# Two transformer layers with sequence mixers and a sparse mixture of experts

A Trainium2 kernel in Tile, and a series of changes to it. Each change is traced through the code, then its result is given.

The kernel runs two layers over 512 tokens, held as four tiles of 128 rows; each layer mixes the sequence and then sends the tokens through 64 experts and a shared expert. `blocks()` lists 36 blocks of 128 token slots, eight with one place and 28 with two, and a loop over them gathers rows by indirect DMA from GpSimd, transposes them on TensorE, applies the expert in `widen`, `turn_back` and `narrow`, and adds the result to `self.x` in `combine`. Expert weights arrive by DMA from `nc.sync` in thirteen buffers that `eslot` takes in turn: three of the ring, four of tag `w2`, four of the tags `whi` and `wlo` that `split` also uses, and two of tag `wx`. The scheduler derives all semaphores from the reads and writes of tiles, and a tile gets a slot of its tag only when one of that tag's slots is free. A runtime loop in `extra` handles experts with more tokens than their slots.

## The inputs

The reference program's inputs, by name, type and shape:

~~~text
x: float32 [1, 512, 1024]
c: float32 [1, 1024]
rpe_bias: float32 [32, 4]
ada_w: float32 [2, 1024, 6144]
ada_b: float32 [2, 6144]
ln_mix_g: float32 [2, 1024]
ln_mix_b: float32 [2, 1024]
ln_ffn_g: float32 [2, 1024]
ln_ffn_b: float32 [2, 1024]
ev_w_in: float32 [1, 1024, 3088]
ev_gk_w2: float32 [1, 16, 256]
ev_gk_b: float32 [1, 256]
ev_norm: float32 [1, 128]
ev_w_out: float32 [1, 1024, 1024]
od_w_in: float32 [1, 1024, 4112]
od_conv_w: float32 [1, 4, 3072]
od_a_log: float32 [1, 8]
od_dt_bias: float32 [1, 8]
od_norm: float32 [1, 128]
od_w_out: float32 [1, 1024, 1024]
moe_router_w: float32 [2, 1024, 64]
moe_router_b: float32 [2, 64]
moe_w_gate: float32 [2, 64, 1024, 256]
moe_w_up: float32 [2, 64, 1024, 256]
moe_w_down: float32 [2, 64, 256, 1024]
sh_w_gate: float32 [2, 1024, 256]
sh_w_up: float32 [2, 1024, 256]
sh_w_down: float32 [2, 256, 1024]
~~~

## The kernel

This version passes the check below. Parts that the changes do not touch are left out, as marked.

~~~python
import math
from contextlib import ExitStack
import numpy as np
import concourse.bass as bass
import concourse.tile as tile
from concourse import mybir
from concourse.bass import ds
F32 = mybir.dt.float32
FR = mybir.dt.float32r
BF = mybir.dt.bfloat16
I32 = mybir.dt.int32
AF = mybir.ActivationFunctionType
OP = mybir.AluOpType
PSUM = bass.MemoryType.PSUM
P = 128
D = 1024
KT = 8
S = 512
TT = 4
HD = 128
E = 64
TOPK = 6
FE = 256
CAP = 128
SINGLE = 2
NXG = 3
FULL = 6
WIDTHS = ((12, 96), (16, 64))
NW2 = 4
NX = 2
LANES = 64
ALPHA = float(4 ** 0.25)
LN_EPS = 1e-5
NORM_EPS = 1e-6
BIG = 1e30
TOP = 3e38
NT4 = 15
OOB = 4096.0
ALONE = SINGLE + FULL
def blocks():
    alone = [((k, 0, P),) for k in range(ALONE)]
    pairs, k = [], ALONE
    for n, w in WIDTHS:
        pairs += [((k + 2 * j, 0, w), (k + 2 * j + 1, w, P - w)) for j in range(n)]
        k += 2 * n
    out = alone[:SINGLE]
    for j, a in enumerate(alone[SINGLE:] + [None]):
        m = len(pairs) // (FULL + 1)
        out += pairs[j * m:(j + 1) * m] + [a] if a else pairs[j * m:]
    return out
BLOCKS = blocks()
SPE = (mybir.EngineType.SP,)
def const_array():
# ... lines 54 to 83 left out
    cols["onehot"] = onehot[:, ::-1]
    at, parts, n = {}, [], 0
    for k, v in cols.items():
        at[k] = (n, n + v.shape[1])
        n += v.shape[1]
        parts.append(np.asarray(v, np.float32))
    return np.ascontiguousarray(np.concatenate(parts, 1)), at
def side(*parts):
    live = [[s[0] if s else 0.0, 1.0 / n, k, g] for k, (g, n, *s) in enumerate(parts)]
    while live:
        p = min(live)
        if next(p[3], live) is live:
            live.remove(p)
        else:
            yield
        p[0] += p[1]
def merge(*parts):
    for _ in side(*parts):
        pass
class Kernel:
    def __init__(self, ctx, tc, d, tap=None, upto=99):
        self.ctx, self.tc, self.nc, self.d = ctx, tc, tc.nc, d
        self.tap = tap or (lambda *a: None)
        self.upto = upto
    def pool(self, name, bufs=1, ctx=None, **kw):
        return (ctx or self.ctx).enter_context(self.tc.tile_pool(name=name, bufs=bufs, reuse_waits="tile", **kw))
    def setup(self):
# ... lines 111 to 120 left out
        self.call = self.cp.tile([P, n], F32, name="call")
        c8 = self.cp.tile([P, KT], F32, name="c8")
# ... lines 123 to 126 left out
        self.cact = self.cp.tile([P, KT], F32, name="cact")
        nc.scalar.activation(self.cact, c8, AF.Silu)
        self.mhalf = self.cp.tile([P, 16], F32, name="mhalf")
        nc.vector.memset(self.mhalf, -0.5)
        self.lncol = self.cp.tile([P, 4, 2, KT], F32, name="lncol")
        self.abcol = self.cp.tile([P, 2, 6, KT], F32, name="abcol")
        self.mod = self.cp.tile([P, 2, 6, KT], F32, name="mod")
    def columns(self):
        nc, d = self.nc, self.d
        self.supper_b = self.cp.tile([P, P], BF, name="supper_b")
        self.ones_b = self.cp.tile([P, P], BF, name="ones_b")
        self.ident_b = self.cp.tile([P, P], BF, name="ident_b")
        self.upper_b = self.cp.tile([P, P], BF, name="upper_b")
# ... lines 140 to 142 left out
        rows = self.wk("rows").rearrange("p (a b) -> p a b", b=P)
        for k, n in enumerate(("ln_mix_g", "ln_mix_b", "ln_ffn_g", "ln_ffn_b")):
            nc.scalar.dma_start(rows[16 * k:16 * k + 16, 0, :], d[n].rearrange("l (k p) -> (l k) p", p=P))
        nc.scalar.dma_start(rows[:96, 1, :], d["ada_b"].rearrange("l (k p) -> (l k) p", p=P))
# ... lines 147 to 151 left out
    PB = {"mm": 3, "tr": 3, "sm": 2}
    def ptile(self, tag, dt=F32, n=512):
        return self.ps.tile([P, n], dt, tag=tag, name="ps_" + tag, bufs=self.PB[tag])
    def wk(self, name):
        return self.small.tile([P, 512], F32, tag="wk2", name=name, bufs=5)
    NRING = 3
    def slot(self):
        return self.ring.tile([P, 2048], F32, tag="w", name="wslot", bufs=self.NRING)
    def slab(self, src, c0, n):
        t = self.slot()
        v = t[:, :KT * n].rearrange("p (k c) -> p k c", k=KT)
        self.nc.sync.dma_start(v, src.rearrange("(p k) c -> p k c", k=KT)[:, :, c0:c0 + n])
        return v
    def split(self, v, eng=None):
        nc = self.nc
        _, k, n = v.shape
        hi = self.ws.tile([P, k, n], FR, tag="whi", name="whi", bufs=2, padded_shape=[P, k, 2048 // k])
        lo = self.ws.tile([P, k, n], FR, tag="wlo", name="wlo", bufs=2, padded_shape=[P, k, 2048 // k])
        nc.scalar.activation(hi, v, AF.Copy)
        (eng or nc.vector).tensor_sub(lo, v, hi.bitcast(F32))
        return hi, lo
    def mm3(self, out, pairs):
        n = len(pairs)
        for i, ((ah, al), (bh, bl)) in enumerate(pairs):
            self.nc.tensor.matmul(out, ah, bh, start=(i == 0), stop=False)
            self.nc.tensor.matmul(out, ah, bl, start=False, stop=False)
            self.nc.tensor.matmul(out, al, bh, start=False, stop=(i == n - 1))
    def rsqrt(self, out, in_, mul, add):
        n = in_.shape[-1]
        t = self.small.tile([P, 32], F32, tag="rs", name="rs", bufs=4)
        self.nc.vector.tensor_scalar(t[:, :n], in_, mul, add, op0=OP.mult, op1=OP.add)
        self.nc.gpsimd.tensor_tensor(out, t[:, :n], self.mhalf[:, :n], op=OP.pow)
    def ada_slabs(self, l, g, pool, ends, slot=None, acc=None):
        nc = self.nc
        new = acc is None
        if new:
            acc = pool.tile([P, 2048], F32, tag="acc", name="acc", bufs=1)
        src = self.d["ada_w"][l].rearrange("(p k) c -> p k c", k=KT)
        def item(k):
            w = slot(k) if slot else self.slot()
            nc.sync.dma_start(w, src[:, k, 2048 * g:2048 * g + 2048])
            if new and k == 0:
                nc.vector.tensor_scalar(acc, w, self.cact[:, 0:1], None, op0=OP.mult)
            else:
                nc.vector.scalar_tensor_tensor(acc, w, self.cact[:, k:k + 1], acc, op0=OP.mult, op1=OP.add)
        return [lambda k=k: item(k) for k in range(KT)] + [lambda: ends(acc)]
# ... lines 198 to 210 left out
    def row(self, out, col):
        for h in range(2):
            pt = self.ptile("tr")
            for k in range(4):
                kk = 4 * h + k
                self.nc.tensor.transpose(pt[:, k * P:(k + 1) * P], col[:, kk:kk + 1].to_broadcast([P, P]),
                                         self.ident)
            self.nc.scalar.activation(out[:, h * 512:(h + 1) * 512], pt, AF.Copy)
    def rows_here(self, new, which, l):
        t = []
        for k in range(2):
            t.append(new("lnrow"))
            self.row(t[k], self.lncol[:, 2 * which + k, l, :])
        return t
    def rows_next(self, new, which, l, nxt):
# ... lines 226 to 228 left out
        cg = self.small.tile([P, 2, KT], F32, tag="cg", name="cg", bufs=2)
# ... lines 230 to 233 left out
        for k in range(2):
            t.append(new("lnrow"))
            self.row(t[k], cg[:, k])
        return t
    def ln_stats(self, x):
        nc = self.nc
        st = self.small.tile([P, 2, 6], F32, tag="bn", name="bn", bufs=4)
        for k in range(2):
            nc.vector.bn_stats(st[:, k], x[:, k * 512:(k + 1) * 512])
        mv = self.small.tile([P, 4], F32, tag="mv", name="mv", bufs=4)
        nc.vector.bn_aggr(mv[:, 0:2], st.rearrange("p a b -> p (a b)"))
        self.rsqrt(mv[:, 2:3], mv[:, 1:2], 1.0, LN_EPS)
        return mv
    def ln_next(self, x, mv, rows, h):
        nc = self.nc
        nc.vector.scalar_tensor_tensor(h, x, mv[:, 0:1], rows[0], op0=OP.subtract, op1=OP.mult)
        nc.vector.scalar_tensor_tensor(h, h, mv[:, 2:3], rows[1], op0=OP.mult, op1=OP.add)
    def ln_shift(self, mv):
        self.nc.vector.scalar_tensor_tensor(mv[:, 3:4], mv[:, 0:1], -1.0, mv[:, 2:3], op0=OP.mult, op1=OP.mult)
    def ln_here(self, x, mv, rows, eng, eng2):
        self.nc.scalar.activation(x, x, AF.Identity, bias=mv[:, 3:4], scale=mv[:, 2:3])
        eng.tensor_mul(x, x, rows[0])
        eng2.tensor_add(x, x, rows[1])
    def new_hT(self):
        hi = self.hTp.tile([P, KT, S], FR, tag="hTh", name="hTh", bufs=1)
        lo = self.hTp.tile([P, KT, S], FR, tag="hTl", name="hTl", bufs=1)
        return hi, lo
# ... lines 261 to 272 left out
    def project_T(self, out, hT, w, c0):
        self.mm3(out, [((w[0][:, k, c0:c0 + P], w[1][:, k, c0:c0 + P]), (hT[0][:, k, :], hT[1][:, k, :]))
                       for k in range(KT)])
    def project(self, out, hT, t, w):
        s = slice(t * P, (t + 1) * P)
        self.mm3(out, [((hT[0][:, k, s], hT[1][:, k, s]), (w[0][:, k, :], w[1][:, k, :]))
                       for k in range(KT)])
    def out_project(self, mixed, w_out, grow, xsrc, fill):
# ... lines 281 to 285 left out
        for t in range(TT):
            x = self.x4.tile([P, D], F32, tag="x", name="x", bufs=TT)
# ... lines 288 to 301 left out
    def new_mixed(self):
        return [self.x4.tile([P, D], F32, tag="x", name="mixed", bufs=TT) for _ in range(TT)]
    def mixer0(self, hT, t4, fill):
# ... lines 305 to 307 left out
        new = lambda n, sh: t4.tile(sh, F32, tag="t4", name=n)
        G = {}
        def slab(c0):
            w = self.first.pop(c0, None) or self.split(self.slab(w_in, c0, 256), nc.gpsimd)
            fill()
            return w
        def tokens(dst, c0):
            w = slab(c0)
            for t in range(TT):
                pt = self.ptile("mm")
                self.project(pt[:, :256], hT, t, w)
                nc.scalar.activation(dst[:, t], pt[:, :256], AF.Copy)
                yield
# ... lines 321 to 442 left out
        def biases():
            rb = self.small.tile([33, 4], F32, name="rb")
# ... lines 445 to 465 left out
        def attention(hp):
            units = [(t, j) for t in range(TT) for j in range(2)]
            A = {}
# ... lines 469 to 479 left out
        def out_gates():
            onorm = t4.tile([P, P], F32, tag="onorm", name="onorm", bufs=1)
# ... lines 482 to 491 left out
        def gla_v():
            for g in range(2):
                yield from tokens(gv[g], 2048 + 256 * g)
# ... lines 495 to 504 left out
    def gates(self, gg, hT, w, onorm):
        nc = self.nc
        for t in range(TT):
            pt = self.ptile("mm")
            self.project(pt[:, :256], hT, t, w)
            nc.scalar.activation(gg[:, t], pt[:, :256], AF.Copy)
            yield
        self.gates_end(gg, onorm)
    def gates_end(self, gg, onorm):
        nc = self.nc
        nc.scalar.activation(gg, gg, AF.Silu)
        gv = gg.rearrange("p t (a b) -> p (t a) b", b=P)
        nc.gpsimd.tensor_mul(gv, gv, onorm[:, None, :].to_broadcast([P, 8, P]))
    def rms_gate(self, mixed, c0, gate, a):
        nc = self.nc
        ss = self.small.tile([P, 2 * TT], F32, tag="ss", name="ss", bufs=3)
# ... lines 521 to 528 left out
    def scores(self, bias, q, k, j, t):
# ... lines 530 to 534 left out
        st = self.small.tile([P, 4], F32, tag="st", name="st", bufs=4)
# ... lines 536 to 541 left out
    def weigh(self, A, t):
        nc = self.nc
        n = P * (t + 1)
        pT = self.ptile("tr")
        for m in range(t + 1):
            nc.tensor.transpose(pT[:, m * P:(m + 1) * P], A["sc"][:, m * P:(m + 1) * P], self.ident)
        A["pS"] = self.wk("pS")
        nc.scalar.activation(A["pS"][:, :n], pT[:, :n], AF.Copy)
    def values(self, mixed, A, v, h, t):
        nc, j = self.nc, h % 2
        po = self.ptile("sm")
        for m in range(t + 1):
            nc.tensor.matmul(po[:, :P], A["pS"][:, m * P:(m + 1) * P], v[:, m, j * P:(j + 1) * P],
                             start=(m == 0), stop=(m == t))
        nc.scalar.activation(mixed[t][:, h * P:(h + 1) * P], po[:, :P], AF.Copy, scale=A["st"][:, 3:4])
    def mixer1(self, hT, t4, st, gate, onorm, cr, hp):
        nc, d = self.nc, self.d
        w_in = d["od_w_in"][0]
        G = {"hT": hT, "t4": t4, "st": st, "w_in": w_in, "mixed": self.new_mixed()}
        pt = self.ptile("sm")
        nc.tensor.transpose(pt[:, :96], cr[:96, :P], self.ident[:96, :96])
        cw = G["cw"] = st.tile([P, 4, 24], F32, name="cw")
# ... lines 564 to 576 left out
        beta = G["beta"] = st.tile([P, TT, 8], F32, name="beta")
# ... lines 578 to 580 left out
        a = st.tile([P, TT, 8], F32, name="araw")
        sp = st.tile([P, TT, 8], F32, name="sp")
        g = st.tile([P, TT, 8], F32, name="gdec")
# ... lines 584 to 594 left out
        gc = G["gc"] = st.tile([P, TT, 8], F32, name="gc")
        eg = st.tile([P, 3, TT, 8], F32, name="eg")
# ... lines 597 to 602 left out
        def rms(i):
            for j in range(2):
                self.rms_gate(G["mixed"], (2 * i + j) * P, pr[i]["gate"], j)
        def ahead(i):
            if i < 4:
                new = (self.gdn_gate(G, pr[1]), 4) if i == 0 else (iter(()), 1)
                yield from side((self.gdn_n(G, pr[i]), 7), (self.gdn_b(G, pr[i]), 2), new)
            if i > 1:
                rms(i - 2)
                yield
            more = self.gdn_kq(G, pr[i + 1]) if i < 3 else self.gdn_gate(G, pr[i - 1])
            if i < 4:
                yield from side((self.gdn_inv16(G, pr[i]), 4), (more, 4))
            else:
                yield from more
# ... lines 618 to 636 left out
    def conv_silu(self, out, pt, cw, ct):
        nc = self.nc
        a = self.wk("conv")
        nc.vector.tensor_scalar(a, pt, cw[:, 3, ct:ct + 1], None, op0=OP.mult)
        for s in range(1, 4):
            nc.vector.scalar_tensor_tensor(a[:, s:], pt[:, :S - s], cw[:, 3 - s, ct:ct + 1], a[:, s:],
                                           op0=OP.mult, op1=OP.add)
        nc.scalar.activation(out, a, AF.Silu)
    def gdn_kq(self, G, p):
        nc, hT, t4 = self.nc, G["hT"], G["t4"]
        hg = p["hg"]
        new = lambda n, sh: t4.tile(sh, F32, tag=n, name=n, bufs=2)
# ... lines 649 to 658 left out
    def gdn_n(self, G, p):
# ... lines 660 to 662 left out
        new = lambda n, sh: t4.tile(sh, F32, tag=n, name=n, bufs=2)
        kn = p["kn"] = new("kn", [P, TT, 2, P])
        rs = st.tile([P, 16], F32, tag="rsn", name="rsn", bufs=2)
        t = st.tile([P, 16], F32, tag="rst", name="rst", bufs=2)
# ... lines 667 to 682 left out
        cols = st.tile([P, 3, TT, 2], F32, tag="cols", name="cols", bufs=2)
# ... lines 684 to 688 left out
        A = p["A"] = new("A", [P, 2 * TT, P])
        dec = []
        for j in range(2):
# ... lines 692 to 695 left out
            er, dt, dn = (t4.tile([P, TT, P], F32, tag="dec", name=n, bufs=6) for n in ("er", "dt", "dn"))
# ... lines 697 to 735 left out
    def gdn_b(self, G, p):
# ... lines 737 to 739 left out
        vb = p["vb"] = t4.tile([P, TT, 2, P], F32, tag="vb", name="vb", bufs=2)
# ... lines 741 to 751 left out
    def gdn_gate(self, G, p):
        p["gate"] = self.gatep.tile([P, TT, 256], F32, tag="gate", name="gate", bufs=2)
        w = self.split(self.slab(G["w_in"], 3072 + 256 * p["hg"], 256), self.nc.gpsimd)
        yield from self.gates(p["gate"], G["hT"], w, G["onorm"])
    def gdn_inv16(self, G, p):
        nc, st, A = self.nc, G["st"], p["A"]
        M = 8
        sm = lambda n, w: st.tile([P, M, w], F32, tag=n, name=n, bufs=1)
        a16, t16 = sm("a16", 16), sm("t16", 16)
        T, V, Y = sm("T32", 32), sm("V32", 32), sm("Y32", 32)
# ... lines 762 to 837 left out
    def gdn_c(self, G, p):
# ... lines 839 to 841 left out
        U = t4.tile([P, 2 * TT, P], F32, tag="U", name="U", bufs=1)
# ... lines 843 to 854 left out
        for c in range(TT):
# ... lines 856 to 861 left out
            vn = st.tile([P, 2, P], F32, tag="vn", name="vn", bufs=2)
            nc.scalar.activation(vn.rearrange("p j v -> p (j v)"), pv[:, :256], AF.Copy)
            if c < TT - 1:
                ps = self.ptile("sm")
                s1 = st.tile([P, 2, P], F32, tag="S", name="S", bufs=2)
# ... lines 867 to 884 left out
    def route(self, l, hT, wp, M, w):
        nc, d = self.nc, self.d
        X = mybir.AxisListType.X
        rb = self.small.tile([P, E], F32, tag="rbias", name="rbias", bufs=1)
# ... lines 889 to 897 left out
        sc = wp.tile([P, TT, E], F32, name="sc")
        nc.scalar.activation(sc.rearrange("p t e -> p (t e)"), pt[:, :TT * E], AF.Sigmoid)
        selx = wp.tile([P, TT, E + 2], F32, name="selx")
# ... lines 901 to 903 left out
        m8 = wp.tile([P, TT, 8, 8], F32, name="m8")
        gs = wp.tile([P, TT, 12], F32, name="gs")
        nc.vector.memset(gs[:, :, 8:], -TOP)
        mv = wp.tile([P, TT, 8], F32, name="mv8")
# ... lines 908 to 914 left out
        gr = wp.tile([P, TT, 12], F32, name="gr")
        for t in range(TT):
            nc.vector.match_replace(gr[:, t], mv[:, t], gs[:, t], TOP)
        gm = wp.tile([P, TT, 8], F32, name="gm")
        pen = wp.tile([P, TT, 8], F32, name="pen")
# ... lines 920 to 927 left out
        er = wp.tile([P, TT, E + 2], F32, name="er")
        for t in range(TT):
            nc.vector.match_replace(er[:, t], mv[:, t], selx[:, t], TOP)
        m = wp.tile([P, TT, E], F32, name="m")
# ... lines 932 to 936 left out
        mT = wp.tile([E, TT, P], BF, name="mT")
        nc.vector.tensor_copy(mT.rearrange("e t p -> e (t p)"), pm[:E, :TT * P])
        place, placeb = self.places(M, wp)
        pt = self.ptile("sm")
        for t in range(TT):
# ... lines 942 to 964 left out
        den = wp.tile([P, 2, TT], F32, name="den")
# ... lines 966 to 977 left out
    def share(self, M):
        nc = self.nc
        cnt, posm, k = M["count"], M["posm"], ALONE
        over = M["pool"].tile([P, TT, max(m for m, _ in WIDTHS)], F32, name="over")
        for m, w in WIDTHS:
            a, b = slice(k, k + 2 * m, 2), slice(k + 1, k + 2 * m, 2)
            o = over[:, :, :m]
            nc.vector.tensor_scalar(o, posm[:, :, a], float(w), float(P - w), op0=OP.is_ge, op1=OP.mult)
            nc.vector.tensor_add(posm[:, :, a], posm[:, :, a], o)
            nc.vector.tensor_scalar(posm[:, :, b], posm[:, :, b], float(w), None, op0=OP.add)
            nc.vector.tensor_scalar(cnt[:, a], cnt[:, a], float(P - w), None, op0=OP.add)
            nc.vector.tensor_scalar(cnt[:, b], cnt[:, b], float(w), None, op0=OP.add)
            k += 2 * m
        nc.vector.tensor_mul(cnt[:E], cnt[:E], self.ident[:E, :E])
        nc.vector.tensor_reduce(M["cnt"], cnt[:E], axis=mybir.AxisListType.X, op=OP.add)
    def places(self, M, wp):
# ... lines 994 to 998 left out
        w = wp.tile([E, 3, E], F32, name="plw")
        col = wp.tile([E, 4], F32, name="plc")
        key, cmp, place = (w[:, k] for k in range(3))
        nc.vector.scalar_tensor_tensor(key, iota, -1.0 / 64, pc[:E, :E], op0=OP.mult, op1=OP.add)
        nc.vector.tensor_scalar(key[:, :SINGLE], iota[:, :SINGLE], -1.0, 2048.0, op0=OP.mult, op1=OP.add)
        nc.vector.tensor_mul(cmp, key, self.ident[:E, :E])
        nc.vector.tensor_reduce(col[:, 0:1], cmp, axis=X, op=OP.add)
# ... lines 1006 to 1012 left out
        pb = wp.tile([E, E], BF, name="plb")
        nc.vector.tensor_scalar(place, iota, col[:, 2:3], None, op0=OP.is_equal)
        nc.vector.tensor_copy(pb, place)
        partb = wp.tile([E, 1], BF, name="partb")
        nc.vector.tensor_copy(partb, part)
        pe = self.ptile("sm")
        nc.tensor.matmul(pe[:1, :E], partb, pb, start=True, stop=True)
        nc.vector.tensor_copy(M["order"], pe[:1, :E])
        return place, pb
    def route_extra(self, M):
        nc = self.nc
        X = mybir.AxisListType.X
        L = LANES
        w = self.wk("rx")
        ex, oh, nb = w[:L, :2 * E], w[:L, 2 * E:5 * E].rearrange("p (k e) -> p k e", e=E), w[:E, 5 * E:5 * E + 4]
        lst, nbb = w[:L, 6 * E:6 * E + 2], w[:E, 7 * E:7 * E + 1].bitcast(BF)[:, :1]
        for k in range(4):
            nc.vector.tensor_scalar(nb[:, k:k + 1], M["cnt"], float(CAP * (k + 1)), None, op0=OP.is_gt)
        nc.vector.tensor_reduce(lst[:, 0:1], nb, axis=X, op=OP.add)
        nc.vector.tensor_copy(nbb, lst[:, 0:1])
        pe = self.ptile("sm")
        nbw = nbb.to_broadcast([E, L])
        nc.tensor.matmul(pe[:L, :E], nbw, self.supper_b[:E, :E], start=True, stop=True)
        nc.tensor.matmul(pe[:L, E:2 * E], nbw, self.upper_b[:E, :E], start=True, stop=True)
        nc.vector.tensor_copy(ex, pe[:L, :2 * E])
        xcol = self.c["part"][:L]
        nc.vector.tensor_scalar(oh[:, 0], ex[:, :E], xcol, None, op0=OP.is_le)
        nc.vector.tensor_scalar(oh[:, 1], ex[:, E:], xcol, None, op0=OP.is_gt)
        nc.vector.tensor_mul(oh[:, 0], oh[:, 0], oh[:, 1])
        nc.vector.tensor_mul(oh[:, 1], oh[:, 0], self.c["iota"][:L, :E])
        nc.vector.tensor_scalar(oh[:, 2], ex[:, :E], xcol, -1.0, op0=OP.subtract, op1=OP.mult)
        nc.vector.scalar_tensor_tensor(oh[:, 2], oh[:, 2], 1.0, oh[:, 0], op0=OP.add, op1=OP.mult)
        nc.vector.tensor_reduce(lst, oh[:, 1:3], axis=X, op=OP.add)
        pl = self.ptile("sm")
        for k in range(2):
            nc.tensor.matmul(pl[:, L * k:L * k + L], lst[:, k:k + 1].to_broadcast([L, P]),
                             self.ident[:L, :L], start=True, stop=True)
        nc.vector.tensor_scalar(M["base"], pl[:, L:2 * L], float(CAP), None, op0=OP.mult)
        nc.vector.tensor_copy(M["list"][:, 0:1], ex[0:1, 2 * E - 1:2 * E])
        nc.vector.tensor_copy(M["list"][:, 1:1 + L], pl[0:1, :L])
    def slots_of(self, M, pos, vals, places):
        nc, ohs = self.nc, []
        for j in places:
            oh = self.tab.tile([P, TT, P], BF, tag="oh", name="oh", bufs=2)
            for t in range(TT):
                nc.vector.tensor_scalar(oh[:, t], self.c["iota"], pos[:, t, j:j + 1], None, op0=OP.is_equal)
            ohs.append(oh)
        yield
        pt = self.ptile("sm")
        o = pt[:, :5]
        for j, oh in zip(places, ohs):
            for t in range(TT):
                nc.tensor.matmul(o, oh[:, t], vals[:, t, j], start=(j == places[0] and t == 0),
                                 stop=(j == places[-1] and t == TT - 1))
        s = self.tab.tile([P, 5], F32, tag="sv", name="sv", bufs=2)
        nc.vector.tensor_copy(s, o)
        t1 = self.tab.tile([P, 3], F32, tag="t1", name="t1", bufs=8)
        idx = self.tab.tile([P, 1], I32, tag="idx", name="idx", bufs=8)
        a, wt, tok = t1[:, 0:1], t1[:, 1:2], t1[:, 2:3]
        nc.vector.scalar_tensor_tensor(a, s[:, 1:2], 128.0, s[:, 0:1], op0=OP.mult, op1=OP.add)
        nc.vector.tensor_scalar(idx, a, OOB, None, op0=OP.add)
        nc.vector.tensor_scalar(tok, a, OOB, None, op0=OP.add)
        nc.vector.tensor_scalar(wt, s[:, 2:3], s[:, 3:4], s[:, 4:5], op0=OP.add, op1=OP.add)
        yield idx, wt, tok
    def gather(self, M, idx, w, tok):
        xg = M["xg"][M["n"] % len(M["xg"])]
        M["n"] += 1
        self.nc.gpsimd.indirect_dma_start(out=xg, out_offset=None, in_=M["hd"],
                                          in_offset=bass.IndirectOffsetOnAxis(ap=idx, axis=0),
                                          bounds_check=S - 1, oob_is_err=False)
        return {"xg": xg, "wt": w, "tok": tok}
    def weight(self, M, l, e, j, slot=None):
        src, k = self.d[("moe_w_gate", "moe_w_up", "moe_w_down")[j]], (KT, KT, 2)[j]
        src = src[l, e] if isinstance(e, int) else src[l, ds(e, 1)].rearrange("o a b -> (o a) b")
        v = (self.eslot(M) if slot is None else slot).rearrange("p (k c) -> p k c", k=k)
        self.nc.sync.dma_start(v, src.rearrange("(p k) c -> p k c", k=k))
        return v
    def turn(self, M, G):
        nc = self.nc
        xT = G["xT"] = M["pool"].tile([P, KT, P], F32, tag="xT", name="xT", bufs=2)
        xv = G["xg"].rearrange("p (c k) -> p k c", k=KT)
        for g in range(2):
            pt = self.ptile("tr")
            for k in range(4):
                nc.tensor.transpose(pt[:, k * P:(k + 1) * P], xv[:, 4 * g + k, :], self.ident)
            nc.scalar.activation(xT[:, 4 * g:4 * g + 4], pt.rearrange("p (k c) -> p k c", k=4), AF.Copy)
    def widen(self, M, G):
        nc, xT = self.nc, G["xT"]
        pg = self.ptile("mm")
        h = G["h"] = M["pool"].tile([P, FE], F32, tag="hh", name="hh", bufs=2)
        for j in range(2):
# ... lines 1104 to 1107 left out
            if j == 0:
                nc.scalar.activation(h, pg[:, cs], AF.Silu)
                yield
            else:
                nc.vector.scalar_tensor_tensor(h, h, G["wt"], pg[:, cs], op0=OP.mult, op1=OP.mult)
    def turn_back(self, M, G):
# ... lines 1114 to 1118 left out
        G["hT"] = M["pool"].tile([P, 2, P], F32, tag="hT", name="hT", bufs=2)
        nc.vector.tensor_copy(G["hT"].rearrange("p k c -> p (k c)"), pt[:, :2 * P])
    def narrow(self, M, G):
        nc, hT, pool = self.nc, G["hT"], M["pool"]
        if "y" not in G:
            G["y"] = [pool.tile([P, D], FR, tag=n, name=n, bufs=2) for n in ("yh", "yl")]
            G["oh"] = pool.tile([P, TT, P], FR, tag="ohs", name="ohs", bufs=2)
        (yh, yl), oh = G["y"], G["oh"]
        for h in range(2):
            py = self.ptile("mm")
            cs = slice(512 * h, 512 * h + 512)
            for k in range(2):
                for a, n, w in G["w"]:
                    nc.tensor.matmul(py[a:a + n], hT[:, k, a:a + n], w[2][:, k, cs], start=(k == 0), stop=(k == 1))
            y = self.wk("y")
            nc.vector.tensor_mul(y, py, M["grow"][:, cs])
            nc.scalar.activation(yh[:, cs], y, AF.Copy)
            nc.vector.tensor_sub(yl[:, cs], y, yh[:, cs].bitcast(F32))
        for t in range(TT):
            nc.vector.tensor_scalar(oh[:, t], self.c["iota"], G["tok"], float(-P * t), op0=OP.subtract, op1=OP.is_equal)
    def combine(self, Gs, t, h):
        nc, cs = self.nc, slice(512 * h, 512 * h + 512)
        po = self.ptile("tr")
        for i, G in enumerate(Gs):
            for k, y in enumerate(G["y"]):
                nc.tensor.matmul(po, G["oh"][:, t], y[:, cs], start=(i + k == 0), stop=(i == len(Gs) - 1 and k == 1))
        nc.vector.tensor_add(self.x[t][:, cs], self.x[t][:, cs], po)
    def eslot(self, M):
        k = M["w"] = (M.get("w", -1) + 1) % (3 + NW2 + 4 + NX)
        if k < 3:
            return self.slot()
        if k < 3 + NW2:
            return self.tab.tile([P, 2048], F32, tag="w2", name="wslot2", bufs=NW2)
        if k < 7 + NW2:
            tag = ("whi", "wlo")[(k - NW2) % 2]
            return self.ws.tile([P, 2048], FR, tag=tag, name=tag, bufs=2).bitcast(F32)
        return M["pool"].tile([P, 2048], F32, tag="wx", name="wslot3", bufs=NX)
    def shared(self, l, hT, wp, ws):
        nc = self.nc
        wg, wu = self.split(ws[0]), self.split(ws[1])
        parts = [self.wk("sh") for _ in range(2)]
        def gate(t):
            pt = self.ptile("mm")
            self.project(pt[:, :FE], hT, t, wg)
            hh = wp.tile([P, FE], F32, tag="shh", name="shh", bufs=2)
            nc.scalar.activation(hh, pt[:, :FE], AF.Silu)
            return hh
        def up(t, hh):
            pt = self.ptile("mm")
            self.project(pt[:, :FE], hT, t, wu)
            nc.vector.tensor_mul(hh, hh, pt[:, :FE])
            pt = self.ptile("tr")
            hv = hh.rearrange("p (c k) -> p k c", k=2)
            for k in range(2):
                nc.tensor.transpose(pt[:, k * P:(k + 1) * P], hv[:, k, :], self.ident)
            nc.vector.tensor_copy(parts[t // 2][:, 256 * (t % 2):256 * (t % 2) + 256], pt[:, :256])
        for t in range(0, TT, 2):
            for u in [(t + k, gate(t + k)) for k in range(2)]:
                up(*u)
        return [p[:, 256 * k:256 * k + 256].rearrange("p (k c) -> p k c", k=2) for p in parts for k in range(2)]
    def shared_end(self, t, h, parts, wd):
        nc = self.nc
        cs = slice(512 * h, 512 * h + 512)
        py = self.ptile("mm")
        for k in range(2):
            nc.tensor.matmul(py, parts[t][:, k], wd[:, k, cs], start=(k == 0), stop=(k == 1))
        nc.vector.tensor_add(self.x[t][:, cs], py, self.x[t][:, cs])
    def moe_in(self, l, new, rows, here):
        nc, tc = self.nc, self.tc
        M = self.M = {"hd": tc.dram_tile([S, D], F32, name=f"hd{l}"), "n": 0}
        hT = self.new_hT()
        for t in range(TT):
            h = new("h")
            mv = self.ln_stats(self.x[t])
            self.ln_next(self.x[t], mv, rows, h)
            self.ln_shift(mv)
            self.ln_here(self.x[t], mv, here, nc.gpsimd, nc.gpsimd)
            self.tap(f"x1_{l}_{t}", self.x[t])
            nc.gpsimd.tensor_scalar(self.x[t], self.x[t], ALPHA, 0.0, op0=OP.mult, op1=OP.add)
# ... lines 1198 to 1200 left out
    def moe(self, l, hT, nxt, pre=None):
        nc, pool, M = self.nc, self.tab, self.M
        M["posm"] = pool.tile([P, TT, E], F32, tag="posm", name="posm")
        tb = M["tb"] = pool.tile([P, 2 * D], BF, tag="tb", name="tb")
# ... lines 1205 to 1208 left out
        lists = pool.tile([P, 2 * E + LANES + 2], F32, tag="lists", name="lists")
        M["count"] = lists[:, E + LANES + 2:]
        M["order"], M["list"] = lists[0:1, :E].bitcast(I32), lists[0:1, E:E + LANES + 1].bitcast(I32)
        M["cnt"] = lists[:E, E + LANES + 1:E + LANES + 2]
        grow = M["grow"] = pool.tile([P, D], F32, tag="grow", name="grow")
        wd = M["wd"] = pool.tile([P, 2, D], F32, tag="wd", name="wd")
        M["xg"] = [pool.tile([P, D], F32, name=f"xg{k}") for k in range(NXG)]
# ... lines 1216 to 1218 left out
        NB = len(BLOCKS)
        def slots():
            if nsl[0] < NB:
                g = self.slots_of(M, M["posm"], M["vals"], [x[0] for x in BLOCKS[nsl[0]]])
                nsl[0] += 1
                yield next(g)
                at.append(next(g))
            yield
        def ahead():
            if at:
                G.append(self.gather(M, *at.pop(0)))
        def fetch():
            if len(W) == NB:
                return
            b = BLOCKS[len(W)]
            es = [i if i < SINGLE else nc.values_load(
                M["order"][:, i:i + 1], engines=SPE, min_val=0, max_val=E - 1,
                skip_runtime_bounds_check_because="the places are a permutation of the experts") for i, _, _ in b]
            w = [[self.weight(M, l, e, j) for e in es] for j in range(3)]
            W.append([(a, n, [w[j][k] for j in range(3)]) for k, (_, a, n) in enumerate(b)])
        with ExitStack() as es:
            wp = M["pool"] = self.pool(f"moe{l}", ctx=es)
            self.row(grow, self.mod[:, l, 5])
            wr = self.split(self.slab(self.d["moe_router_w"][l], 0, E))
            ws = [self.slab(self.d[n][l], 0, FE) for n in ("sh_w_gate", "sh_w_up")]
            self.route(l, hT, wp, M, wr)
            for b in range(SINGLE):
                merge((slots(), 2))
                ahead()
            self.share(M)
            fetch()
            fetch()
            nc.sync.dma_start(wd, self.d["sh_w_down"][l].rearrange("(p k) c -> p k c", k=2))
            for k in range(2):
                nc.gpsimd.tensor_mul(wd[:, k], wd[:, k], grow)
            parts = self.shared(l, hT, wp, ws)
            self.tap(f"posm{l}", M["posm"])
        self.hes.close()
        with ExitStack() as es:
            M["pool"] = self.pool(f"exp{l}", ctx=es)
            todo, units = [], []
            for _ in range(NXG - SINGLE):
                merge((slots(), 2))
                ahead()
            merge((slots(), 2))
            for b in range(NB + 1):
                up, sl = None, slots()
                next(sl)
                if b < NB:
                    fetch()
                    if b == 0:
                        self.turn(M, G[0])
                    G[b]["w"] = W[b]
                    up = self.widen(M, G[b])
                    next(up)
                if b > 0:
                    self.turn_back(M, G[b - 1])
                if b + 1 < NB:
                    ahead()
                    self.turn(M, G[b + 1])
                for u in units[:4]:
                    u()
                if up:
                    next(up, None)
                next(sl, None)
                for u in units[4:]:
                    u()
                units = []
                if b > 0:
                    self.narrow(M, G[b - 1])
                    todo.append(G[b - 1])
                if b == NB - 2 and pre:
                    pre(False)
                if b == NB - 8:
                    wds = [wd[:, 1], wd[:, 0]]
                    new = lambda n: wds.pop()
                    M["rows"] = self.rows_here(new, 1, l) if nxt is None else self.rows_next(new, 1, l, nxt)
                if len(todo) == 2 or todo and b >= NB - 1:
                    units += [lambda g=todo, t=t, h=h: self.combine(g, t, h) for t in range(TT) for h in range(2)]
                    todo = []
                if b == 4:
                    self.route_extra(M)
                if 4 <= b < 20 and b % 2 == 0:
                    self.shared_end((b - 4) // 4, b // 2 % 2, parts, wd)
            self.extra(M, l)
            M["h"], M["mv"] = M["xg"] + [M["tb"].bitcast(F32)], []
            def sums(t):
                for u in units[2 * t:2 * t + 2]:
                    u()
            def stats(t):
                M["mv"].append(self.ln_stats(self.x[t]))
            mv = M["mv"]
            def norm(t, eng, eng2):
# ... lines 1312 to 1317 left out
                yield
            with self.tc.manual_schedule(engines={mybir.EngineType.DVE, mybir.EngineType.Pool}):
                first = norm(0, nc.gpsimd, nc.gpsimd)
                for t in range(TT):
                    sums(t)
                    if nxt and t:
                        self.ln_next(self.x[t - 1], mv[t - 1], M["rows"], M["h"][t - 1])
                    stats(t)
                    if nxt and t == 0:
                        pre(True)
                    if not nxt and t:
                        self.ln_shift(mv[t - 1])
                        if t < 3:
                            next(first)
                if nxt:
                    self.ln_next(self.x[3], mv[3], M["rows"], M["h"][3])
                else:
                    merge((norm(1, nc.vector, nc.vector), 1))
                    merge((norm(2, nc.vector, nc.gpsimd), 1))
                    self.ln_shift(mv[3])
                    merge((norm(3, nc.vector, nc.vector), 1))
    def moe_end(self, l, xd, early):
# ... lines 1340 to 1344 left out
        r = self.tab.tile([P, 2048], F32, tag="w2", name="here", bufs=NW2)
        r = [r[:, D:], r[:, :D]]
        here = self.rows_here(lambda n: r.pop(), 1, l)
        for t in range(TT):
            eng = (nc.vector, nc.gpsimd)[t // 2]
            self.ln_shift(M["mv"][t])
            self.ln_here(self.x[t], M["mv"][t], here, eng, eng)
            nc.scalar.dma_start(xd[t * P:(t + 1) * P], self.x[t])
        return hT
    def extra(self, M, l):
        nc, tc, pool = self.nc, self.tc, M["pool"]
        n = nc.values_load(M["list"][0:1, 0:1], min_val=0, max_val=LANES)
        ws = [self.slot()] + [self.tab.tile([P, 2048], F32, tag="w2", name="xw", bufs=NW2) for _ in range(2)]
        y, oh = (self.ws.tile([P, 2048], FR, tag=n, name=n, bufs=2) for n in ("whi", "wlo"))
        with tc.For_i(0, n, 1) as i:
            q = nc.values_load(M["list"][0:1, ds(i + 1, 1)], min_val=0, max_val=E - 1)
            e = nc.values_load(M["order"][0:1, ds(q, 1)], min_val=0, max_val=E - 1)
            b = pool.tile([P, 1], F32, name="xb")
            pos = pool.tile([P, TT, 1], F32, name="xpos")
            vals = pool.tile([P, TT, 1, 5], BF, name="xvals")
            nc.vector.tensor_copy(b, M["base"][:, ds(i, 1)])
            nc.vector.tensor_copy(vals, M["vals"][:, :, ds(q, 1), :])
            nc.vector.tensor_scalar(pos, M["posm"][:, :, ds(q, 1)], b, None, op0=OP.subtract)
            G = self.gather(M, *list(self.slots_of(M, pos, vals, [0]))[1])
            G["w"] = [(0, P, [self.weight(M, l, e, j, ws[j]) for j in range(3)])]
            G["y"], G["oh"] = [y[:, :D], y[:, D:]], oh[:, :TT * P].rearrange("p (t s) -> p t s", t=TT)
            self.turn(M, G)
            for _ in self.widen(M, G):
                pass
            self.turn_back(M, G)
            self.narrow(M, G)
            for t in range(TT):
                for h in range(2):
                    self.combine([G], t, h)
    def start(self, hT, t4):
        nc, d = self.nc, self.d
        xT = [t4.tile([P, 2, S], F32, tag="t4", name="xT") for _ in range(4)]
        for t in range(TT):
            x = t4.tile([P, D], F32, tag="t4", name="x0")
# ... lines 1384 to 1392 left out
        md = self.small.tile([P, 2, KT], F32, name="md0")
# ... lines 1394 to 1409 left out
        def slot(k):
            if k % 7 < 3:
                return self.slot()
            tag = ("whi", "wlo")[k % 2]
            return self.ws.tile([P, 2048], FR, tag=tag, name=tag, bufs=2).bitcast(F32)
        acc = t4.tile([P, 2048], F32, tag="acc", name="acc", bufs=1)
# ... lines 1416 to 1424 left out
    def run(self):
# ... lines 1426 to 1430 left out
        with ExitStack() as es:
            t4 = self.pool("t40", bufs=NT4, ctx=es)
            self.start(hT, t4)
            self.columns()
            todo = [(0, 1), (0, 2), (1, 0), (1, 1), (1, 2)]
            queue = []
            def fill(n=3):
                for _ in range(n):
                    if not queue:
                        if not todo:
                            return
                        l, g = todo.pop(0)
                        queue.extend(self.ada_slabs(l, g, t4, self.mod_end(l, g)))
                    queue.pop(0)()
            mixed = self.mixer0(hT, t4, fill)
            new = lambda n: t4.tile([P, D], F32, tag="t4", name=n)
            grow = new("grow")
            while len(todo) > 2:
                fill(1)
            self.row(grow, self.mod[:, 0, 2])
            rows = self.rows_next(new, 0, 0, (self.mod[:, 0, 3], self.mod[:, 0, 4]))
            here = self.rows_here(new, 0, 0)
            self.out_project(mixed, d["ev_w_out"][0], grow, d["x"][0], fill)
            while todo or queue:
                fill(1)
            hT = self.moe_in(0, new, rows, here)
        xd = self.tc.dram_tile([S, D], F32, name="xd")
        tes = ExitStack()
        self.tab = self.pool("tab0", ctx=tes)
        wg = []
        def pre(last):
            if last:
                wg[0] = self.split(wg[0], nc.gpsimd)
            else:
                wg.append(self.slab(d["od_w_in"][0], 3072, 256))
        self.moe(0, hT, (self.mod[:, 1, 0], self.mod[:, 1, 1]), pre)
        self.hTp = self.pool("hT1", ctx=self.hes, side="right")
        ges = ExitStack()
        self.gatep = self.pool("gate", ctx=ges, side="right")
        onorm = self.gatep.tile([P, P], F32, tag="onorm", name="onorm", bufs=1)
        nc.scalar.dma_start(onorm, bass.AP(tensor=d["od_norm"].tensor, offset=d["od_norm"].offset,
                                           ap=[[0, P], [1, P]]))
        cr = self.gatep.tile([P, P], F32, tag="cr", name="cr", bufs=1)
        nc.scalar.dma_start(cr[:96], d["od_conv_w"][0].rearrange("k (c p) -> (k c) p", p=P))
        hp = self.gatep.tile([P, 2, 8], F32, tag="hp", name="hp", bufs=1)
        for k, n in enumerate(("od_a_log", "od_dt_bias")):
            nc.scalar.dma_start(hp[:, k], bass.AP(tensor=d[n].tensor, offset=d[n].offset, ap=[[0, P], [1, 8]]))
        gate = self.gatep.tile([P, TT, 256], F32, tag="gate", name="gate", bufs=2)
        def early(hT, t):
            pt = self.ptile("mm")
            self.project(pt[:, :256], hT, t, wg[0])
            nc.scalar.activation(gate[:, t], pt[:, :256], AF.Copy)
# ... lines 1483 to 1486 left out
        with ExitStack() as es:
            t4 = self.pool("t41", ctx=es)
            mixed = self.mixer1(hT, t4, self.pool("gdn", ctx=es), gate, onorm, cr, hp)
            ges.close()
            tags = ["kraw", "qraw", "kn", "att", "A", "vb"]
            n = [0]
            def new(name):
                n[0] += 1
                return t4.tile([P, D], F32, tag=tags[n[0] % 6], name=name, bufs=2)
# ... lines 1496 to 1500 left out
            hT = self.moe_in(1, new, rows, here)
        self.tab = self.pool("tab1")
        self.moe(1, hT, None)
def build(tc, d, tap=None, upto=99):
    with ExitStack() as ctx:
        Kernel(ctx, tc, d, tap, upto).run()
_INS = ["x", "c", "rpe_bias", "ada_w", "ada_b", "ln_mix_g", "ln_mix_b", "ln_ffn_g", "ln_ffn_b",
# ... lines 1508 to 1511 left out
def kernel(**inputs):
# ... lines 1513 to 1519 left out
    for name in _INS + ["consts"]:
        a = arrays[f"in_{name}_dram"]
        d[name] = nc.dram_tensor(f"in_{name}_dram", a.shape, mybir.dt.from_np(a.dtype), kind="ExternalInput").ap()
    d["out"] = nc.dram_tensor("out_0_dram", (1, S, D), F32, kind="ExternalOutput").ap()
# ... lines 1524 to 1528 left out
~~~

## The check

Each version is built for the chip and then run in the instruction-level simulator with its race detector on. The run must end, and the outputs must be finite and agree with the reference within bounds. A version can fail by a data race (a PSUM bank conflict among them), a semaphore race, a deadlock, NaN or inf, wrong values, a read of memory that it has not written, or a refusal by the build. The simulator fills memory that was never written with NaN and refuses most reads of bytes that still belong to an earlier tile. Tile gives a tile its slot at its first write; tiles of one tag take their slots in the order in which the code first writes them, while other ready work may be reordered; a deadlock over slots is found when the kernel is built.

## Change 1, to the kernel above

~~~diff
--- before.py
+++ after.py
@@ -22,12 +22,13 @@
 TOPK = 6
 FE = 256
 CAP = 128
-SINGLE = 2
+SINGLE = 3
 NXG = 3
-FULL = 6
+FULL = 5
 WIDTHS = ((12, 96), (16, 64))
 NW2 = 4
-NX = 2
+NW3 = 1
+NX = 1
 LANES = 64
 ALPHA = float(4 ** 0.25)
 LN_EPS = 1e-5
@@ -1144,15 +1145,18 @@
                 nc.tensor.matmul(po, G["oh"][:, t], y[:, cs], start=(i + k == 0), stop=(i == len(Gs) - 1 and k == 1))
         nc.vector.tensor_add(self.x[t][:, cs], self.x[t][:, cs], po)
     def eslot(self, M):
-        k = M["w"] = (M.get("w", -1) + 1) % (3 + NW2 + 4 + NX)
+        k = M["w"] = (M.get("w", -1) + 1) % (3 + NW2 + NW3 + 4 + NX)
         if k < 3:
             return self.slot()
         if k < 3 + NW2:
             return self.tab.tile([P, 2048], F32, tag="w2", name="wslot2", bufs=NW2)
+        k -= NW3
+        if k < 3 + NW2:
+            return self.tab.tile([P, 2048], F32, tag="w3", name="wslot3", bufs=NW3)
         if k < 7 + NW2:
             tag = ("whi", "wlo")[(k - NW2) % 2]
             return self.ws.tile([P, 2048], FR, tag=tag, name=tag, bufs=2).bitcast(F32)
-        return M["pool"].tile([P, 2048], F32, tag="wx", name="wslot3", bufs=NX)
+        return M["pool"].tile([P, 2048], F32, tag="wx", name="wslot4", bufs=NX)
     def shared(self, l, hT, wp, ws):
         nc = self.nc
         wg, wu = self.split(ws[0]), self.split(ws[1])
@@ -1246,8 +1250,8 @@
                 merge((slots(), 2))
                 ahead()
             self.share(M)
-            fetch()
-            fetch()
+            for _ in range(SINGLE):
+                fetch()
             nc.sync.dma_start(wd, self.d["sh_w_down"][l].rearrange("(p k) c -> p k c", k=2))
             for k in range(2):
                 nc.gpsimd.tensor_mul(wd[:, k], wd[:, k], grow)
~~~

The change raises SINGLE to three and lowers FULL to five, moves one weight buffer from tag wx to a new tag w3 in self.tab, and fetches three blocks before shared runs. Two things are to be checked: whether the three gathers issued before share use posm columns that share leaves unchanged, and whether the whi and wlo slots that shared's split needs can be freed without waiting on later code.

`slots()` takes its places from `BLOCKS`, whose first three entries are `alone[:SINGLE]`, places 0, 1 and 2. `share` starts at `k = ALONE`, and `SINGLE + FULL` is still 8, so it rewrites `posm` from column 8 on. The three early gathers use columns that `share` leaves unchanged.

Three fetches of one expert each take nine weights. In `eslot`, counts 0 to 2 go to the ring, 3 to 6 to `w2` and 7 to `w3`; count 8 becomes 7 and picks `("whi", "wlo")[3 % 2]`. This `wlo` tile, block 2's down weight, precedes `shared`'s splits and stays until that block's `narrow`. The low half of `wg` takes the second slot, and that of `wu` finds none.

`wg` is read until `gate(3)`. `up(0)` and `up(1)` need `wu` and hold two of three `mm` slots; `gate(2)` holds the third, since its `shh` tile waits for one of two that the same `up` calls hold. So `gate(3)` cannot start, and the `mm` tiles of `narrow` come after it: the circle is closed.

Verdict: it deadlocks.

Result: the version deadlocked.

~~~text
DeadlockException: Deadlock detected!
Tile wlo_3260 (needed by I-3262, InstTensorTensor from kernel.py::172) is waiting for a slot of tag 'wlo' (without tag= or offset=, a tile's tag is its name) of pool 'ws' (bufs=2); all of that tag's slots are held by wlo_3250, wlo_3256.
Tile wslot_3238 (needed by I-3239, InstDMACopy from kernel.py::1089) is waiting for a slot of tag 'w' of pool 'ring' (bufs=3); all of that tag's slots are held by wslot_2965, wslot_3234, wslot_3236.
Tile ps_mm_3406 (needed by I-3407, InstMatmult from kernel.py::177) is waiting for a slot of tag 'mm' of pool 'ps' (bufs=3); all of that tag's slots are held by ps_mm_3319, ps_mm_3349, ps_mm_3379.
[cut]
~~~

## Change 2, to the kernel above

~~~diff
--- before.py
+++ after.py
@@ -22,12 +22,17 @@
 TOPK = 6
 FE = 256
 CAP = 128
-SINGLE = 2
+SINGLE = 3
 NXG = 3
-FULL = 6
+FULL = 5
 WIDTHS = ((12, 96), (16, 64))
 NW2 = 4
-NX = 2
+NW3 = 1
+NX = 1
+EARLY = 8
+LEAD = 3
+FIRST = 4
+EVERY = 5
 LANES = 64
 ALPHA = float(4 ** 0.25)
 LN_EPS = 1e-5
@@ -44,9 +49,9 @@
         pairs += [((k + 2 * j, 0, w), (k + 2 * j + 1, w, P - w)) for j in range(n)]
         k += 2 * n
     out = alone[:SINGLE]
-    for j, a in enumerate(alone[SINGLE:] + [None]):
-        m = len(pairs) // (FULL + 1)
-        out += pairs[j * m:(j + 1) * m] + [a] if a else pairs[j * m:]
+    for j, a in enumerate(alone[SINGLE:]):
+        pairs.insert(FIRST + j * EVERY, a)
+    out += pairs
     return out
 BLOCKS = blocks()
 SPE = (mybir.EngineType.SP,)
@@ -1144,15 +1149,18 @@
                 nc.tensor.matmul(po, G["oh"][:, t], y[:, cs], start=(i + k == 0), stop=(i == len(Gs) - 1 and k == 1))
         nc.vector.tensor_add(self.x[t][:, cs], self.x[t][:, cs], po)
     def eslot(self, M):
-        k = M["w"] = (M.get("w", -1) + 1) % (3 + NW2 + 4 + NX)
+        k = M["w"] = (M.get("w", -1) + 1) % (3 + NW2 + NW3 + 4 + NX)
         if k < 3:
             return self.slot()
         if k < 3 + NW2:
             return self.tab.tile([P, 2048], F32, tag="w2", name="wslot2", bufs=NW2)
+        k -= NW3
+        if k < 3 + NW2:
+            return self.tab.tile([P, 2048], F32, tag="w3", name="wslot3", bufs=NW3)
         if k < 7 + NW2:
             tag = ("whi", "wlo")[(k - NW2) % 2]
             return self.ws.tile([P, 2048], FR, tag=tag, name=tag, bufs=2).bitcast(F32)
-        return M["pool"].tile([P, 2048], F32, tag="wx", name="wslot3", bufs=NX)
+        return M["pool"].tile([P, 2048], F32, tag="wx", name="wslot4", bufs=NX)
     def shared(self, l, hT, wp, ws):
         nc = self.nc
         wg, wu = self.split(ws[0]), self.split(ws[1])
@@ -1227,15 +1235,22 @@
         def ahead():
             if at:
                 G.append(self.gather(M, *at.pop(0)))
-        def fetch():
-            if len(W) == NB:
-                return
-            b = BLOCKS[len(W)]
-            es = [i if i < SINGLE else nc.values_load(
-                M["order"][:, i:i + 1], engines=SPE, min_val=0, max_val=E - 1,
-                skip_runtime_bounds_check_because="the places are a permutation of the experts") for i, _, _ in b]
-            w = [[self.weight(M, l, e, j) for e in es] for j in range(3)]
-            W.append([(a, n, [w[j][k] for j in range(3)]) for k, (_, a, n) in enumerate(b)])
+        def loads():
+            for b in BLOCKS:
+                es = [i if i < SINGLE else nc.values_load(
+                    M["order"][:, i:i + 1], engines=SPE, min_val=0, max_val=E - 1,
+                    skip_runtime_bounds_check_because="the places are a permutation of the experts") for i, _, _ in b]
+                w = [[] for _ in es]
+                W.append([(a, n, x) for (_, a, n), x in zip(b, w)])
+                for j in range(3):
+                    for e, x in zip(es, w):
+                        x.append(self.weight(M, l, e, j))
+                        yield
+        load, started = loads(), [0]
+        def fetch(n):
+            while started[0] < n:
+                next(load)
+                started[0] += 1
         with ExitStack() as es:
             wp = M["pool"] = self.pool(f"moe{l}", ctx=es)
             self.row(grow, self.mod[:, l, 5])
@@ -1246,8 +1261,7 @@
                 merge((slots(), 2))
                 ahead()
             self.share(M)
-            fetch()
-            fetch()
+            fetch(EARLY)
             nc.sync.dma_start(wd, self.d["sh_w_down"][l].rearrange("(p k) c -> p k c", k=2))
             for k in range(2):
                 nc.gpsimd.tensor_mul(wd[:, k], wd[:, k], grow)
@@ -1265,7 +1279,7 @@
                 up, sl = None, slots()
                 next(sl)
                 if b < NB:
-                    fetch()
+                    fetch(sum(3 * len(x) for x in BLOCKS[:b + LEAD]))
                     if b == 0:
                         self.turn(M, G[0])
                     G[b]["w"] = W[b]
@@ -1298,8 +1312,8 @@
                     todo = []
                 if b == 4:
                     self.route_extra(M)
-                if 4 <= b < 20 and b % 2 == 0:
-                    self.shared_end((b - 4) // 4, b // 2 % 2, parts, wd)
+                if 8 <= b < 24 and b % 2 == 0:
+                    self.shared_end((b - 8) // 4, b // 2 % 2, parts, wd)
             self.extra(M, l)
             M["h"], M["mv"] = M["xg"] + [M["tb"].bitcast(F32)], []
             def sums(t):
~~~

The change fetches expert weights one at a time through a loads generator, eight before shared, adds the w3 buffer, builds the block order by insertion, and moves shared_end later. Two things are to be checked: whether the eight early weights leave shared's split the whi and wlo slots it needs, and whether every list in W[b] is full before widen and narrow read it.

`fetch(EARLY)` runs `next(load)` eight times, so `eslot` sees counts 0 to 7: three ring tiles, four `w2`, and at 7 `k -= NW3` gives 6, the `w3` tile. None has tag `whi` or `wlo`. Those tags, two slots each, go to the router's split, which `route` reads, then to `wg` and `wu`. Ring weights 1 and 2 wait for `ws[0]` and `ws[1]`, which these splits release. Count 8, a `wlo` tile, is fetched at b = 0, after `shared`.

Each pass with `b < NB` asks for `sum(3 * len(x) for x in BLOCKS[:b + LEAD])`, all weights through block b + 2. `loads` yields once per append, so `W[b]` is full before `G[b]["w"] = W[b]`. The sum ends at 192, the number of yields. A weight finds a buffer of its tag free at the latest when the weights thirteen or more earlier are released, and these lie at least two blocks back, so no block waits on itself.

The inserts at 4, 9, 14, 19 and 24 keep all 36 blocks. `shared_end` reads `wd` at b = 8 to 22, before rows overwrite it at b = 28.

Verdict: it passes the check.

Result: the version passed the check.

## Change 3, to the kernel above

~~~diff
--- before.py
+++ after.py
@@ -22,12 +22,17 @@
 TOPK = 6
 FE = 256
 CAP = 128
-SINGLE = 2
+SINGLE = 3
 NXG = 3
-FULL = 6
+FULL = 5
 WIDTHS = ((12, 96), (16, 64))
 NW2 = 4
-NX = 2
+NW3 = 1
+NX = 1
+EARLY = 8
+LEAD = 3
+FIRST = 4
+EVERY = 5
 LANES = 64
 ALPHA = float(4 ** 0.25)
 LN_EPS = 1e-5
@@ -1144,15 +1149,18 @@
                 nc.tensor.matmul(po, G["oh"][:, t], y[:, cs], start=(i + k == 0), stop=(i == len(Gs) - 1 and k == 1))
         nc.vector.tensor_add(self.x[t][:, cs], self.x[t][:, cs], po)
     def eslot(self, M):
-        k = M["w"] = (M.get("w", -1) + 1) % (3 + NW2 + 4 + NX)
+        k = M["w"] = (M.get("w", -1) + 1) % (3 + NW2 + NW3 + 4 + NX)
         if k < 3:
             return self.slot()
         if k < 3 + NW2:
             return self.tab.tile([P, 2048], F32, tag="w2", name="wslot2", bufs=NW2)
+        k -= NW3
+        if k < 3 + NW2:
+            return self.tab.tile([P, 2048], F32, tag="w3", name="wslot3", bufs=NW3)
         if k < 7 + NW2:
             tag = ("whi", "wlo")[(k - NW2) % 2]
             return self.ws.tile([P, 2048], FR, tag=tag, name=tag, bufs=2).bitcast(F32)
-        return M["pool"].tile([P, 2048], F32, tag="wx", name="wslot3", bufs=NX)
+        return M["pool"].tile([P, 2048], F32, tag="wx", name="wslot4", bufs=NX)
     def shared(self, l, hT, wp, ws):
         nc = self.nc
         wg, wu = self.split(ws[0]), self.split(ws[1])
@@ -1246,8 +1254,8 @@
                 merge((slots(), 2))
                 ahead()
             self.share(M)
-            fetch()
-            fetch()
+            for _ in range(SINGLE):
+                fetch()
             nc.sync.dma_start(wd, self.d["sh_w_down"][l].rearrange("(p k) c -> p k c", k=2))
             for k in range(2):
                 nc.gpsimd.tensor_mul(wd[:, k], wd[:, k], grow)
~~~

The change sets SINGLE to three and FULL to five, trades one wx buffer for a w3 buffer, fetches SINGLE whole blocks before shared, and defines four constants that nothing reads. Two things are to be checked: whether every eslot tile taken by the early fetches leaves shared's split able to obtain its whi and wlo slots, and whether BLOCKS still covers each place's token slots exactly once.

`for _ in range(SINGLE):` fetches blocks 0, 1 and 2, three weights each, so `M["w"]` runs from 0 to 8. Three tiles go to the ring, four to `w2`, and count 7 to `w3`. Count 8 leaves `k -= NW3` as 7, misses `k < 3 + NW2`, and takes tag `wlo`, which has `bufs=2`. Only `narrow` of block 2 reads it. `shared` splits `ws[0]` into the other slot, and the low half of `ws[1]` has none.

A slot can come back in two ways. `wg` is released after `gate(3)`; ahead of it in `mm` stand `up(0)` and `up(1)`, stalled on `wu`, and `gate(2)`, whose `shh` tile needs one of the two those `up` calls still read. They fill all three `mm` slots. Block 2's `narrow` needs `mm` tiles ordered after `gate(3)`. Neither way opens.

With `FULL` at 5, `m` is 28 // 6 = 4: five runs of four pairs and a lone block, then `pairs[20:]`. The 36 blocks name 64 places once each, so coverage holds, but `shared` stops at `wu`.

Verdict: it deadlocks.

Result: the version deadlocked.

~~~text
DeadlockException: Deadlock detected!
Tile wlo_3260 (needed by I-3262, InstTensorTensor from kernel.py::176) is waiting for a slot of tag 'wlo' (without tag= or offset=, a tile's tag is its name) of pool 'ws' (bufs=2); all of that tag's slots are held by wlo_3250, wlo_3256.
Tile wslot_3238 (needed by I-3239, InstDMACopy from kernel.py::1093) is waiting for a slot of tag 'w' of pool 'ring' (bufs=3); all of that tag's slots are held by wslot_2965, wslot_3234, wslot_3236.
Tile ps_mm_3406 (needed by I-3407, InstMatmult from kernel.py::181) is waiting for a slot of tag 'mm' of pool 'ps' (bufs=3); all of that tag's slots are held by ps_mm_3319, ps_mm_3349, ps_mm_3379.
[cut]
~~~

## Change 4, to the kernel above

~~~diff
--- before.py
+++ after.py
@@ -1074,9 +1074,9 @@
         nc.vector.tensor_scalar(tok, a, OOB, None, op0=OP.add)
         nc.vector.tensor_scalar(wt, s[:, 2:3], s[:, 3:4], s[:, 4:5], op0=OP.add, op1=OP.add)
         yield idx, wt, tok
-    def gather(self, M, idx, w, tok):
+    def gather(self, M, idx, w, tok, step=1):
         xg = M["xg"][M["n"] % len(M["xg"])]
-        M["n"] += 1
+        M["n"] += step
         self.nc.gpsimd.indirect_dma_start(out=xg, out_offset=None, in_=M["hd"],
                                           in_offset=bass.IndirectOffsetOnAxis(ap=idx, axis=0),
                                           bounds_check=S - 1, oob_is_err=False)
@@ -1120,10 +1120,7 @@
         nc.vector.tensor_copy(G["hT"].rearrange("p k c -> p (k c)"), pt[:, :2 * P])
     def narrow(self, M, G):
         nc, hT, pool = self.nc, G["hT"], M["pool"]
-        if "y" not in G:
-            G["y"] = [pool.tile([P, D], FR, tag=n, name=n, bufs=2) for n in ("yh", "yl")]
-            G["oh"] = pool.tile([P, TT, P], FR, tag="ohs", name="ohs", bufs=2)
-        (yh, yl), oh = G["y"], G["oh"]
+        yh, yl = G["y"] = [pool.tile([P, D], FR, tag=n, name=n, bufs=2) for n in ("yh", "yl")]
         for h in range(2):
             py = self.ptile("mm")
             cs = slice(512 * h, 512 * h + 512)
@@ -1134,6 +1131,7 @@
             nc.vector.tensor_mul(y, py, M["grow"][:, cs])
             nc.scalar.activation(yh[:, cs], y, AF.Copy)
             nc.vector.tensor_sub(yl[:, cs], y, yh[:, cs].bitcast(F32))
+        oh = G["oh"] = pool.tile([P, TT, P], FR, tag="ohs", name="ohs", bufs=2)
         for t in range(TT):
             nc.vector.tensor_scalar(oh[:, t], self.c["iota"], G["tok"], float(-P * t), op0=OP.subtract, op1=OP.is_equal)
     def combine(self, Gs, t, h):
@@ -1191,7 +1189,6 @@
             h = new("h")
             mv = self.ln_stats(self.x[t])
             self.ln_next(self.x[t], mv, rows, h)
-            self.ln_shift(mv)
             self.ln_here(self.x[t], mv, here, nc.gpsimd, nc.gpsimd)
             self.tap(f"x1_{l}_{t}", self.x[t])
             nc.gpsimd.tensor_scalar(self.x[t], self.x[t], ALPHA, 0.0, op0=OP.mult, op1=OP.add)
~~~

The change gives gather a step argument, has narrow always allocate its own yh, yl and ohs tiles, and removes the ln_shift call from moe_in. Two things are to be checked: whether free yh, yl and ohs slots exist when extra calls narrow before the last combine has run, and whether mv[:, 3:4] is written before ln_here reads it in moe_in.

`extra` follows the block loop. With 36 blocks, the `combine` calls of block 34 are queued at b = 35 and made at b = 36; those of block 35 are queued at b = 36 and made in `sums`, after `extra`. So one of the two slots of `yh`, `yl` and `ohs` is held and one is free, and the body of `extra` needs one of each. What `extra` puts in `G["y"]` and `G["oh"]` is replaced before any write. This place holds, and `step=1` leaves `gather` as it was.

In `moe_in`, `ln_stats` makes `mv` with four columns. `nc.vector.bn_aggr` writes `mv[:, 0:2]`, `self.rsqrt` writes `mv[:, 2:3]`, and `ln_next` only reads `mv`. Column 3 is written by `ln_shift`, whose call is gone.

`ln_here` then passes `bias=mv[:, 3:4]` to `nc.scalar.activation`. The Trainium skill's page "ScalarE: Activation LUTs" gives the result as `func(scale * in + bias)`, so the bias is read. At t = 0 of layer 0 that column is unwritten; on a chip, stale bytes would spoil `self.x` too.

Verdict: it reads memory that it has not written, or goes out of bounds.

Result: the version read memory that it had not written, or went out of bounds.

~~~text
RuntimeError: Attempt to read data for sbuf tensor mv_2806 (id: 265) accessed memory that's uninitialized
~~~
